# A change to a kernel

A Trainium2 kernel in raw Bass. Each change is traced through the code before it is run; then its result is given, and at the end why.

## The inputs

From the reference program:

~~~python
D_MODEL = 1024
BATCH = 1
SEQ = 512
DEPTH = 2
CHUNK = 64
QBLK = 128
POOL_WIDTH = D_MODEL
POOL_GROUPS = 4
POOL_GROUP = POOL_WIDTH // POOL_GROUPS
POOL_WINDOWS = (2, 4, 8, 16)
DIFF_QK_DIM = 128
DIFF_V_DIM = 2 * DIFF_QK_DIM
DIFF_HEADS = D_MODEL // DIFF_V_DIM
DIFF_QK_WIDTH = DIFF_HEADS * 2 * DIFF_QK_DIM
DIFF_V_WIDTH = DIFF_HEADS * DIFF_V_DIM
ROT_DIM = DIFF_QK_DIM // 4
ROPE_THETA = 500000.0
N_BRANCHES = 2
IN_WIDTH = POOL_WIDTH + 2 * DIFF_QK_WIDTH + DIFF_V_WIDTH + N_BRANCHES * D_MODEL
FFN_HIDDEN = -(-8 * D_MODEL // (3 * 256)) * 256
NORM_EPS = 1e-6
HEAD_DIM = 64
BRANCH_WIDTH = D_MODEL
N_BRANCH = 3
SSM_INNER = BRANCH_WIDTH
SSM_HEAD_DIM = 64
SSM_HEADS = SSM_INNER // SSM_HEAD_DIM
SSM_GROUPS = 4
SSM_HEADS_PER_GROUP = SSM_HEADS // SSM_GROUPS
SSM_STATE = 128
SSM_CONV_DIM = SSM_INNER + 2 * SSM_GROUPS * SSM_STATE
CONV_WIDTH = 4
SSD_CHUNK = 128
SWA_HEADS = BRANCH_WIDTH // HEAD_DIM
SWA_KV_HEADS = 4
SWA_GROUP = SWA_HEADS // SWA_KV_HEADS
def setup_inputs(seed=0):
    out = dict(first_inputs(seed))
    for name, value in second_inputs(seed + 1).items():
        if name != "x":
            out[name + "_2"] = value
    return out
def setup_inputs(seed=0):
    import zlib
    import numpy as np
    out = dict(_drawn_inputs(seed))
    spreads = {}
    factors = {'q_norm_g': 5.807,
     'k_norm_g': 5.933,
     'lam_k2': 4.165,
     'subln_g': 4.354,
     'pool_scale': 4.314,
     'norm2_g': 2.721,
     'conv_b_2': 41.787,
     'sinks_2': 64.0,
     'gate_bias_2': 15.19,
     'norm_w_2': 3.75,
     'd_skip_2': 64.0,
     'ssm_norm_w_2': 5.798,
     'f_bias_2': 64.0}
    for name, (base, spread) in spreads.items():
        noise = np.random.default_rng([zlib.crc32(name.encode()), seed]).standard_normal(out[name].shape)
        drawn = base * np.exp(spread * noise) if base else spread * noise
        out[name] = __import__('jax').numpy.asarray(drawn.astype(out[name].dtype))
    for name, factor in factors.items():
        out[name] = (out[name] * factor).astype(out[name].dtype)
    return out
~~~

## The kernel

This version passes the check below. Parts that the changes do not touch are left out, as marked.

~~~python
import math
from contextlib import ExitStack
import numpy as np
import concourse.bass as bass
from concourse import mybir
F32 = mybir.dt.float32
F32R = mybir.dt.float32r
I32 = mybir.dt.int32
ALU = mybir.AluOpType
ACT = mybir.ActivationFunctionType
AX = mybir.AxisListType
P = 128
D = 1024
S = 512
DEPTH = 2
KT = D // P
QB = S // P
FFN = 2816
FT = FFN // P
EPS = 1e-6
HEADS1 = 4
GROUPS = 4
UNITS = 16
WAVE = UNITS * P
W_POOL, W_POOLW, W_HEAD, W_OUT1, W_FFN, W_DOWN = 0, 8, 9, 25, 29, 51
# ... lines 26 to 28 left out
NWAVES = DEPTH * (N1 + N2)
P_N1, P_N2, P_PS, P_QG, P_KG, P_SUB, P_LAM, P_LINIT, P_LREST, NP1 = 0, 8, 16, 24, 25, 26, 28, 32, 33, 34
# ... lines 31 to 36 left out
FAR = 3.0e38
NEG = -1.0e30
# ... lines 39 to 44 stand in the diff
    c, k = divmod(u % UNITS, PAIRS)
    return 2 * c + k % 2, k // 2
# ... lines 47 to 68 left out
class Steps:
    def __init__(self, engine, sem, apart):
        self.engine, self.sem, self.apart, self.n, self.seen = engine, sem, apart, 0, 0
    def begin(self):
        assert self.seen == self.n
        self.apart(self.engine)
        self.engine.sem_clear(self.sem)
        self.n = self.seen = 0
    def __call__(self, instruction):
        instruction.then_inc(self.sem, 1)
        self.n += 1
    def done(self):
        self.engine.wait_ge(self.sem, self.n)
# ... lines 82 to 88 stand in the diff
            return stack.enter_context(nc.sbuf_tensor(name, shape, dt))
        def sem(name):
            return ctx.enter_context(nc.semaphore(name))
        psum = ctx.enter_context(nc.psum_tensor("banks", [P, 8, S], F32))
        def bank(n, m=1):
            return psum[:, n:n + m, :] if m > 1 else psum[:, n, :]
# ... lines 95 to 97 left out
        xhi = sb("xhi", [P, KT, S], F32R)
        xlo = sb("xlo", [P, KT, S], F32R)
        raw = [sb(f"raw{i}", [P, WAVE]) for i in range(2)]
# ... lines 101 to 107 left out
        wide_mask = sb("wide_mask", [P, C_C1 - C_WM2])
# ... lines 109 to 114 stand in the diff
            return wide_mask[:, S - w:S]
        big = ExitStack()
        yhi = sb("yhi", [P, KT, S], F32R, big)
        ylo = sb("ylo", [P, KT, S], F32R, big)
        merged = sb("merged", [P, KT, S], F32, big)
        sg = sb("sg", [P, KT, S], F32, big)
        mask_in = sg[:, 0, 0:P]
        t1 = ExitStack()
        pb = [sb(f"pb{i}", [P, 2, 16 + S], F32, t1) for i in range(3)]
# ... lines 124 to 138 left out
        second = ExitStack()
# ... lines 140 to 166 left out
        second.close()
        big.close()
        rot_k, swa_kv = q2[:, 3, :], v2[:, :, 128:256]
        swa_q, swa_v = (q2[:, 0:3, :], q3), (v2[:, :, 0:64], v2[:, :, 64:128])
# ... lines 171 to 176 stand in the diff
        ffn = ExitStack()
        hhi = sb("hhi", [P, FT, S], F32R, ffn)
        hlo = sb("hlo", [P, FT, S], F32R, ffn)
# ... lines 180 to 186 stand in the diff
        s_par_free = sem("s_par_free")
        raw_full = [sem(f"raw_full{i}") for i in range(2)]
        split = sem("split")
        wave_done = sem("wave_done")
        drained = [sem(f"drained{i}") for i in range(2)]
        act_own, dve_own = sem("act_own"), sem("dve_own")
        s_proj = [sem(f"projected_{b}") for b in "abc"]
        sems = {}
        def s(name):
            if name not in sems:
                sems[name] = sem(name)
            return sems[name]
        passed = {e.engine: sem("passed_" + n) for e, n in (
            (nc.tensor, "tensor"), (nc.scalar, "scalar"), (nc.vector, "vector"), (nc.gpsimd, "gpsimd"))}
        def apart(engine):
            engine.sem_inc(passed[engine.engine], 1)
# ... lines 203 to 213 stand in the diff
                for p in range(2):
                    sp.wait_ge(split, 2 * j + p - 1)
                    sp.dma_start(raw[p][:, :], weights[2 * j + p]).then_inc(raw_full[p], 16)
            sp.wait_ge(s("x_done"), 1)
            sp.dma_start(out, merged[:, :, :]).then_inc(s("stored"), 16)
            sp.wait_ge(s("stored"), 16)
        @block.gpsimd
        def _(pool):
            PART = WAVE // 4
            def split_wave(p, n):
                pool.wait_ge(raw_full[p], 8 * (n - p) + 16)
                apart(pool)
                def high(c):
                    w = slice(c * PART, (c + 1) * PART)
                    pool.tensor_scalar(whi[p][:, w], raw[p][:, w], 1.0, 1.0, ALU.mult, ALU.mult).then_inc(s("hi_written"), 1)
                def low(c):
                    w = slice(c * PART, (c + 1) * PART)
                    pool.wait_ge(s("hi_written"), 4 * n + c + 1)
                    return pool.tensor_tensor(wlo[p][:, w], raw[p][:, w], whi[p][:, w].bitcast(F32), ALU.subtract)
# ... lines 233 to 245 left out
        def _(pe):
            def start_wave(n, p, banks=True):
                pe.wait_ge(split, n + 1)
                if banks:
                    pe.wait_ge(drained[p], n - p + 2)
            def tile_product(dst, p, unit, hi, lo, ks, step=1, start=True, stop=True):
                for i, k in enumerate(ks):
                    w = slice((unit + i * step) * P, (unit + i * step + 1) * P)
                    last_k = i == len(ks) - 1
                    pe.matmul(dst, whi[p][:, w], hi[:, k, :], start=start and i == 0, stop=False)
                    pe.matmul(dst, whi[p][:, w], lo[:, k, :], start=False, stop=False)
                    mm = pe.matmul(dst, wlo[p][:, w], hi[:, k, :], start=False, stop=stop and last_k)
                return mm
            def wave_t(n, p, hi, lo, ready=None, first_bank=None, last_first=False):
                start_wave(n, p)
                first_bank = 2 * p if first_bank is None else first_bank
                if ready is None:
                    for f in range(2):
                        mm = tile_product(bank(first_bank + f), p, f * KT, hi, lo, range(KT))
                        if last_first and f == 0:
                            mm.then_inc(s("last_first"), 1)
                else:
                    for k in range(KT):
                        ready(k)
                        for f in range(2):
                            mm = tile_product(bank(first_bank + f), p, f * KT + k, hi, lo, [k],
                                              start=k == 0, stop=k == KT - 1)
                mm.then_inc(wave_done, 1)
# ... lines 274 to 299 left out
            def norm_sums(it, i, order):
                pe.wait_ge(s("norm_added"), 4 * it + i + 1)
                for b in range(QB):
                    mm = pe.matmul(psum[:, 4, b:b + 1], merged[:, order[i], b * P:(b + 1) * P], ones[:, 0:1],
                                   start=i == 0 and b == 0, stop=i == 3, skip_group_check=True)
                if i == 3:
                    mm.then_inc(s("norm_sums"), 1)
# ... lines 307 to 313 stand in the diff
                    if k % 2 == 0:
                        pe.wait_ge(s(name), 4 * L + k // 2 + 1)
                for i in range(4):
# ... lines 317 to 333 stand in the diff
                    pe.wait_ge(s("pooled"), 4 * L + g + 1)
                    if g >= 2:
                        pe.wait_ge(s("pool_read"), 4 * L + g - 1)
                    for f in range(2):
                        mm = tile_product(bank(4 + 2 * (g % 2) + f), 0, g * 4 + f * 2, yhi, ylo, (2 * g, 2 * g + 1))
# ... lines 339 to 341 left out
                mm.then_inc(wave_done, 1)
                pe.wait_ge(s_setup, 2)
                def tail(it, step):
                    if step == 0:
                        pe.wait_ge(s("o_added"), it + 1)
                        column_sums(psum[:, 4, 0:QB], sq4, [0]).then_inc(s("o_sums"), 1)
                    else:
                        pe.wait_ge(s("o_diag"), it + 1)
                        pe.matmul(bank(5), ones, sq4[:, 2, :], start=True, stop=True).then_inc(s("o_spread"), 1)
                def outputs_read(it):
                    pe.wait_ge(s("o_out"), it)
                def head(h, first):
# ... lines 354 to 432 left out
                    fill(1).then_inc(wave_done, 1)
                head(0, True)
# ... lines 435 to 445 stand in the diff
                    start_wave(base + W_DOWN + i, p, banks=False)
# ... lines 447 to 459 left out
                    mm.then_inc(wave_done, 1)
                down(0, 1, 2, start=True)
                pe.wait_ge(s("hidden"), FT * (L + 1))
                apart(pe)
                with pe.Fori(0, 4) as j:
                    down(2 * j + 1, 0, 4 * j + 4)
# ... lines 466 to 473 stand in the diff
                for p in range(2):
                    start_wave(base + p, p)
                    for k in range(KT):
                        if p == 0:
                            normed(L + 2 * DEPTH)(k)
                        mm = tile_product(bank(2 * p), p, k, xhi, xlo, [k], start=k == 0, stop=k == KT - 1)
                    mm.then_inc(wave_done, 1)
# ... lines 481 to 620 left out
                def swa_scores(k):
# ... lines 622 to 626 left out
                    r, hf = swa_unit(2 * k)
# ... lines 628 to 645 left out
                def swa_output(k):
                    g, m = divmod(k, SWA_PAIRS)
                    r, hf = swa_unit(2 * k)
# ... lines 649 to 795 left out
                output_waves(base + W_OUT2, 0, "merged2", L, L + 2 * DEPTH + 1, operand=(xhi, xlo))
            norm_spread(3 * DEPTH)
        @block.scalar
        def _(act):
# ... lines 800 to 805 stand in the diff
                        act.wait_ge(s("x_last"), output + 1)
                        act.activation(merged[:, t, :], x[:, t, :], ACT.Square).then_inc(s("last_squared"), 1)
                        act.wait_ge(s("x_pair"), 4 * it + i - 3)
                        act.activation(merged[:, t + 1, :], x[:, t + 1, :], ACT.Square).then_inc(s("norm_squared"), 1)
                        continue
# ... lines 811 to 834 stand in the diff
                act.activation(lamc[:, 2:4], psum[:, 4, 0:2], ACT.Exp).then_inc(s("lam_exp"), 1)
                act.wait_ge(s("phase1"), L + 1)
                apart(act)
                with act.Fori(0, HEADS1) as h:
                    it = L * HEADS1 + h
                    n = base + 4 * h + W_HEAD
                    for c, (b0, gain) in enumerate(((2, P_QG), (0, P_KG))):
                        act.wait_ge(wave_done, n + c + 1)
                        own.begin()
                        act.activation(sq4[:, 2 * c:2 * c + 2, :], bank(b0, 2), ACT.Square).then_inc(s("qk_squared"), 1)
# ... lines 845 to 860 left out
                    def turned_out(i):
                        act.wait_ge(s("turned1"), 4 * it + i + 1)
                        act.activation(at[:, 0:i + 1, i * P:(i + 1) * P],
                                       psum[:, 7, 0:(i + 1) * P].rearrange("p (j n) -> p j n", n=P),
                                       ACT.Copy).then_inc(s("turned_out1"), 1)
                    for i in range(QB):
# ... lines 867 to 869 left out
                        if i == 0:
                            act.wait_ge(wave_done, n + 3)
# ... lines 872 to 874 left out
                    act.activation(at[:, 0:2, :], bank(2, 2), ACT.Copy).then_inc(s("o_out"), 1)
                    act.wait_ge(s("o_out"), it + 1)
                    act.activation(sq4[:, 0:2, :], at[:, 0:2, :], ACT.Square).then_inc(s("o_squared"), 1)
                    act.wait_ge(wave_done, n + 4)
                    act.activation(qk[:, 0:2, :], bank(0, 2), ACT.Tanh, scale=0.5).then_inc(s("gate1"), 1)
# ... lines 880 to 888 stand in the diff
                        act.wait_ge(wave_done, n + 1)
# ... lines 890 to 896 stand in the diff
            act.dma_start(wide_mask[:, :], const[:, C_WM2:C_C1]).then_inc(s("rot2"), 16)
            with act.Fori(0, DEPTH) as L:
                base = L * N2 + DEPTH * N1
                act.wait_ge(s("x_out2"), L + 1)
                act.dma_start(par[:, 0:NP2], par2[L]).then_inc(s_par, 16)
                act.wait_ge(s_par, 16 * (L + DEPTH + 1))
# ... lines 903 to 1004 left out
                def swa_half_out(i):
# ... lines 1006 to 1009 left out
                    else:
                        act.wait_ge(wave_done, swa + w + 1)
# ... lines 1012 to 1015 left out
                    elif kind == "z":
                        act.activation(fox_y[g % 2][:, half, :], bank(b), ACT.Tanh, scale=0.5).then_inc(s("swa_z"), 1)
                    else:
                        f = 2 * g + half
# ... lines 1020 to 1026 stand in the diff
                act.wait_ge(wave_done, swa + 1)
                swa_kv_out(0, 2)
                swa_v_out(0)
                act.wait_ge(wave_done, swa + 2)
# ... lines 1031 to 1073 left out
                def half_out(w, half):
# ... lines 1075 to 1077 left out
                    else:
                        act.wait_ge(wave_done, n + 1)
# ... lines 1080 to 1082 left out
                    if kind == 0 and g < GROUPS:
                        act.activation(fox_y[g % 2][:, half, :], src, ACT.Tanh, scale=0.5).then_inc(s("fox_z"), 1)
# ... lines 1085 to 1088 left out
                    elif kind == 3:
                        act.activation(fox_v[to][:, 2 * half:2 * half + 2, :], src.rearrange("p (b n) -> p b n", b=2), ACT.Copy)\
                           .then_inc(drained[p], 1)
# ... lines 1092 to 1098 stand in the diff
                for k in range(STEPS):
# ... lines 1100 to 1115 left out
        def _(dve):
            own = Steps(dve, dve_own, apart)
            def rsqrt(b, n, scale):
                m, u, v, root = (psum[:, b, 64 + 16 * i:64 + 16 * i + n] for i in range(4))
                r = rstd[:, 0:n]
                own(dve.tensor_scalar(m, psum[:, b, 0:n], scale, EPS, ALU.mult, ALU.add))
                own.done()
                own(dve.tensor_scalar(r.bitcast(I32), m.bitcast(I32), -0.5, MAGIC, ALU.mult, ALU.add))
                for to in (r, r, root):
                    own.done()
                    own(dve.scalar_tensor_tensor(u, r, -0.5, m, ALU.mult, ALU.mult))
                    own.done()
                    own(dve.scalar_tensor_tensor(v, u, 1.0, r, ALU.mult, ALU.mult))
                    own.done()
                    own(dve.scalar_tensor_tensor(to, v, 1.5, r, ALU.add, ALU.mult))
                own.done()
                return root
            def diagonals(dst, root):
# ... lines 1134 to 1139 stand in the diff
                root = rsqrt(4, QB, 1.0 / D)
                diagonals(sg[:, 0, :], root).then_inc(s(name + "_diag"), 1)
                dve.wait_ge(s(name + "_spread"), it + 1)
                def low(t):
                    dve.wait_ge(s(name + "_hi"), KT * it + t + 1)
                    dve.tensor_tensor(xlo[:, t, :], merged[:, t, :], xhi[:, t, :].bitcast(F32), ALU.subtract)\
                       .then_inc(s(name + "_split"), 1)
                if last_norm(it):
                    for t in range(KT):
                        own(dve.scalar_tensor_tensor(merged[:, t, :], x[:, t, :], par[:, gain + t:gain + t + 1], bank(5),
                                                     ALU.mult, ALU.mult))
                    own.done()
                    return
                for t in range(KT):
                    dve.scalar_tensor_tensor(merged[:, t, :], x[:, t, :], par[:, gain + t:gain + t + 1], bank(5),
                                             ALU.mult, ALU.mult).then_inc(s(name + "_scaled"), 1)
                    if t >= 1:
                        dve.wait_ge(s(name + "_scaled"), KT * it + t)
                        low(t - 1)
                dve.wait_ge(s(name + "_scaled"), KT * it + KT)
                low(KT - 1)
            def add_squares(it, i, order):
                dve.wait_ge(s("norm_squared"), 4 * it + i + 1)
                dve.tensor_tensor(merged[:, order[i], :], merged[:, order[i], :], merged[:, order[i] + 1, :], ALU.add)\
                   .then_inc(s("norm_added"), 1)
            for first in drained:
# ... lines 1166 to 1184 stand in the diff
                                      ALU.mult, ALU.mult))
# ... lines 1186 to 1230 left out
                with dve.Fori(0, HEADS1) as h:
# ... lines 1232 to 1245 left out
                    root = rsqrt(6, 16, 1.0 / P)
# ... lines 1247 to 1255 left out
                    dve.nop().then_inc(s("k_ready"), 1)
# ... lines 1257 to 1263 stand in the diff
                    def combine(i):
# ... lines 1265 to 1272 left out
                        dve.scalar_tensor_tensor(pr[:, 0, w], pr[:, 0, w], rs[:, 2 * i:2 * i + 1], pr[:, 1, w],
                                                 ALU.mult, ALU.subtract).then_inc(s("weights1"), 1)
# ... lines 1275 to 1288 left out
                    root = rsqrt(4, QB, 1.0 / 256)
                    diagonals(sq4[:, 2, :], root).then_inc(s("o_diag"), 1)
# ... lines 1291 to 1295 left out
                    own(dve.tensor_tensor(merged[:, bass.ds(2 * h, 2), :], merged[:, bass.ds(2 * h, 2), :], at[:, 2:4, :], ALU.add))
                    own.done()
                    dve.nop().then_inc(s("head_done"), 1)
                    t = bass.ds(2 * h, 2)
# ... lines 1300 to 1311 stand in the diff
                            dve.wait_ge(s("last_squared"), output + 1)
                        else:
                            dve.tensor_tensor(x[:, t:t + 2, :], x[:, t:t + 2, :], bank(2 * p, 2), ALU.add)\
                               .then_inc(s("x_pair"), 1)
# ... lines 1316 to 1324 stand in the diff
                        dve.wait_ge(s("silu1"), m + 1)
                        own(dve.scalar_tensor_tensor(hg[:, p, :], hg[:, p, :], 1.0, bank(2 * p), ALU.add, ALU.mult))
                        own.done()
                        own(dve.scalar_tensor_tensor(hf[:, p, :], hg[:, p, :], 0.5, bank(2 * p + 1), ALU.mult, ALU.mult))
                        own.done()
                        dve.nop().then_inc(s("hid"), 1)
                        dve.nop().then_inc(drained[p], 2)
# ... lines 1332 to 1346 stand in the diff
            with dve.Fori(0, DEPTH) as L:
                base = L * N2 + DEPTH * N1
                dve.wait_ge(s_par, 16 * (L + DEPTH + 1))
                norm("norm", L + 2 * DEPTH, R_N)
# ... lines 1351 to 1356 left out
                for a, c in enumerate((R_DTB, R_FB)):
                    dve.wait_ge(wave_done, base + a + 1)
# ... lines 1359 to 1401 left out
                with dve.Fori(0, GROUPS) as g:
# ... lines 1403 to 1474 left out
                    def output(t):
# ... lines 1476 to 1503 left out
                    root = rsqrt(4, QB, 1.0 / 256)
# ... lines 1505 to 1531 left out
                def swa_rope(g, piece):
# ... lines 1533 to 1538 left out
                    dve.tensor_tensor(q, q, turned, ALU.add).then_inc(s("swa_roped"), 1)
                def swa_maxima(u):
# ... lines 1541 to 1547 stand in the diff
                                                     nsink[:, sink:sink + 1], ALU.add, ALU.min, st2[:, 1, c + b:c + b + 1]))
                    own.done()
# ... lines 1550 to 1562 left out
                def swa_use(i):
# ... lines 1564 to 1566 left out
                    elif kind == "z":
                        yg = fox_y[g % 2][:, half, :]
                        dve.wait_ge(s("swa_z"), 2 * (L * GROUPS + g) + half + 1)
                        dve.scalar_tensor_tensor(yg, yg, 1.0, bank(3 - i % 2), ALU.add, ALU.mult).then_inc(drained[w % 2], 1)
                def swa_gated(g):
                    yg = fox_y[g % 2]
                    p, count = swa_drained(SWA_HALVES.index((SWA_WAVES.index(("z", g)), "z", g, 1)))
                    dve.wait_ge(s("swa_outputs"), SWA_STEPS * L + SWA_PAIRS * (g + 1))
                    dve.wait_ge(drained[p], swa + count)
# ... lines 1576 to 1582 stand in the diff
                    swa_rope(0, piece)
# ... lines 1584 to 1615 left out
                def fox_maxima(u):
# ... lines 1617 to 1623 stand in the diff
                def fox_divide(u):
# ... lines 1625 to 1631 left out
                def fox_gate(g, half):
                    yg = fox_y[g % 2][:, half, :]
                    dve.wait_ge(s("fox_z"), 2 * (L * GROUPS + g) + half + 1)
                    dve.scalar_tensor_tensor(yg, yg, 1.0, bank(2 + half), ALU.add, ALU.mult).then_inc(drained[1], 1)
                def fox_gated(g):
                    yg = fox_y[g % 2]
                    dve.wait_ge(s("fox_outputs"), STEPS * L + PAIRS * (g + 1))
                    dve.wait_ge(drained[1], fox + 4 * g + 6)
# ... lines 1640 to 1646 stand in the diff
                for k in range(STEPS):
# ... lines 1648 to 1687 left out
def columns(v):
    return np.asarray(v).reshape(-1, P).T
# ... lines 1690 to 1697 left out
def halves(w):
    order = np.arange(w.shape[-1]).reshape(-1, 8, 16)[:, [0, 2, 1, 3, 4, 5, 6, 7]].reshape(-1)
# ... lines 1700 to 1754 left out
def params2(d):
# ... lines 1756 to 1760 left out
    for i in range(DEPTH):
        tables.append(np.concatenate([
# ... lines 1763 to 1769 left out
            columns(np.repeat(d["d_skip_2"][i], 64)),
            columns(d["ssm_norm_w_2"][i]),
# ... lines 1772 to 1777 stand in the diff
    c[:, C_ID:C_ID + P] = np.eye(P)
# ... lines 1779 to 1802 left out
def kernel(**inputs):
    import concourse.bacc as bacc
    from concourse.bass_utils import run_bass_kernel_spmd
    d = {name: np.asarray(value) for name, value in inputs.items()}
    waves = [w for i in range(DEPTH) for w in pack1(i, d)] + [w for i in range(DEPTH) for w in pack2(i, d)]
    arrays = {
        "weights": np.stack(waves),
# ... lines 1810 to 1815 stand in the diff
    args = [nc.dram_tensor(name, a.shape, F32, kind="ExternalInput").ap() for name, a in arrays.items()]
    out = nc.dram_tensor("out", (P, KT, S), F32, kind="ExternalOutput").ap()
    program(nc, *args, out)
    result = run_bass_kernel_spmd(nc, [arrays], core_ids=[0]).results[0]["out"]
    return np.asarray(result).transpose(1, 0, 2).reshape(D, S).T.reshape(1, S, D)
~~~

## The check

Each version is built for the chip and then run in the instruction-level simulator with its race detector on. The run must end, and the outputs must be finite and agree with the reference within bounds. A version can fail by a data race, a semaphore race, a deadlock, NaN or inf, wrong values, a read of memory that it has not written, or a refusal by the build. The simulator fills memory that was never written with NaN and refuses most reads of bytes that still belong to an earlier tile.

## Change 1, to the kernel above

~~~diff
--- before.py
+++ after.py
@@ -39,6 +39,8 @@
 MAGIC = 1597463007.0
 IN_ORDER = (0, 2, 4, 6)
 DOWN_ORDER = (4, 0, 2, 6)
+def tiles(order):
+    return [t + i for t in order for i in range(2)]
 PAIRS = 8
 STEPS = GROUPS * PAIRS
 def fox_unit(u):
@@ -82,7 +84,7 @@
         self.seen = self.n
     def done_before(self, last):
         self.engine.wait_ge(self.sem, self.n - last)
-def program(nc, weights, par1, par2, const, x_in, out, NWAVES=NWAVES):
+def program(nc, weights, par1, par2, const, norm_gains, x_in, out, NWAVES=NWAVES):
     ctx = ExitStack()
     with ctx:
         def sb(name, shape, dt=F32, stack=ctx):
@@ -109,6 +111,7 @@
         nsink = sb("nsink", [P, 64])
         rstd = sb("rstd", [P, 16])
         lamc = sb("lamc", [P, 64])
+        gains = sb("gains", [P, 64])
         ident = cst[:, C_ID:C_ID + P]
         ones = cst[:, C_ONE:C_ONE + P]
         def blocked(w):
@@ -171,6 +174,7 @@
         fox_q = (sg[:, 0:4, :], q2)
         fox_v = (sg[:, 4:6, :].rearrange("p a n -> p (a n)").rearrange("p (c n) -> p c n", c=QB), v2)
         fox_y = (yb2[:, 0:2, :], yb2[:, 2:4, :])
+        spread = sg[:, 7, :]
         cv = merged[:, 0:4, :]
         xdt = merged[:, 4:6, :].rearrange("p a n -> p (a n)").rearrange("p (c n) -> p c n", c=QB)
         dm = merged[:, 6:8, :]
@@ -180,7 +184,7 @@
         hg = sb("hg", [P, 2, S], F32, ffn)
         hf = sb("hf", [P, 2, S], F32, ffn)
         ffn.close()
-        s_x, s_const = sem("s_x"), sem("s_const")
+        s_x, s_const = [sem(f"s_x{i}") for i in range(2)], sem("s_const")
         s_masks, s_tables = sem("s_masks"), sem("s_tables")
         s_setup = sem("s_setup")
         s_par = sem("s_par")
@@ -203,11 +207,13 @@
         block = ctx.enter_context(nc.Block())
         @block.sync
         def _(sp):
-            sp.dma_start(x[:, :, :], x_in).then_inc(s_x, 16)
+            sp.dma_start(raw[0][:, :], weights[0]).then_inc(raw_full[0], 16)
+            sp.dma_start(gains[:, :], norm_gains).then_inc(s_x[0], 16)
+            for i, t in enumerate(DOWN_ORDER):
+                sp.dma_start(x[:, t:t + 2, :], x_in[:, t:t + 2, :]).then_inc(s_x[i // 2], 16)
             sp.dma_start(cst[:, :], const[:, 0:C_MT]).then_inc(s_const, 16)
+            sp.dma_start(raw[1][:, :], weights[1]).then_inc(raw_full[1], 16)
             sp.dma_start(mask_in, const[:, C_MT:C_WM1]).then_inc(s_masks, 16)
-            for p in range(2):
-                sp.dma_start(raw[p][:, :], weights[p]).then_inc(raw_full[p], 16)
             sp.dma_start(rot[:, :, :], const[:, C_C1:C_C2].rearrange("p (a n) -> p a n", a=2)).then_inc(s_tables, 16)
             sp.dma_start(wide_mask[:, 0:S], const[:, C_WM1:C_WM2]).then_inc(s_tables, 16)
             with sp.Fori(1, NWAVES // 2) as j:
@@ -307,7 +313,22 @@
             def norm_spread(it):
                 pe.wait_ge(s("norm_diag"), it + 1)
                 pe.matmul(bank(5), ones, sg[:, 0, :], start=True, stop=True).then_inc(s("norm_spread"), 1)
-            def output_waves(first, q, name, L, it, between=None, operand=(yhi, ylo)):
+            def raw_waves(it, n, p, order, between):
+                for w in range(2):
+                    start_wave(n + w, (p + w) % 2)
+                    for i, k in enumerate(order):
+                        if w == 0:
+                            pe.wait_ge(s("z_split"), KT * it + i + 1)
+                        for f in range(2):
+                            mm = tile_product(bank(2 * ((p + w) % 2) + f), (p + w) % 2, f * KT + k, xhi, xlo, [k],
+                                              start=i == 0, stop=i == KT - 1)
+                        if i == KT - 1:
+                            mm.then_inc(wave_done, 1)
+                        elif w == 1:
+                            mm.then_inc(s("z_read"), 1)
+                        if (w, i) in between:
+                            between[w, i]()
+            def output_waves(first, q, name, L, it, between=None, operand=(yhi, ylo), last=True):
                 def ready(k):
                     if between is not None and k in (1, 4):
                         between(k // 3)
@@ -317,17 +338,20 @@
                     wave_t(first + i, (q + i) % 2, *operand, ready if i == 0 else None, last_first=i == 3)
                     if i:
                         norm_sums(it, i - 1, IN_ORDER)
-                norm_sums(it, 3, IN_ORDER)
+                if last:
+                    norm_sums(it, 3, IN_ORDER)
             def normed(it):
                 return lambda k: pe.wait_ge(s("norm_split"), KT * it + k + 1)
             pe.wait_ge(s_const, 16)
-            for i in range(4):
-                norm_sums(0, i, IN_ORDER)
             with pe.Fori(0, DEPTH) as L:
                 base = L * N1
-                norm_spread(2 * L)
-                for g in range(4):
-                    wave_t(base + 2 * g, 0, xhi, xlo, normed(2 * L) if g == 0 else None)
+                def pool_sums(i):
+                    return lambda: norm_sums(2 * L, i, DOWN_ORDER)
+                raw_waves(2 * L, base, 0, tiles(DOWN_ORDER),
+                          {(0, 1): pool_sums(0), (0, 3): pool_sums(1), (0, 5): pool_sums(2), (0, 6): pool_sums(3),
+                           (1, 1): lambda: norm_spread(2 * L)})
+                for g in range(1, 4):
+                    wave_t(base + 2 * g, 0, xhi, xlo, normed(2 * L) if g == 1 else None)
                     wave_t(base + 2 * g + 1, 1, xhi, xlo)
                 start_wave(base + W_POOLW, 0, banks=False)
                 for g in range(4):
@@ -435,11 +459,13 @@
                 with pe.Fori(1, HEADS1) as h:
                     head(h, False)
                 outputs_read((L + 1) * HEADS1)
-                output_waves(base + W_OUT1, 1, "merged1", L, 2 * L + 1, lambda step: tail((L + 1) * HEADS1 - 1, step))
-                norm_spread(2 * L + 1)
-                wave_t(base + W_FFN, 1, xhi, xlo, normed(2 * L + 1))
-                wave_t(base + W_FFN + 1, 0, xhi, xlo)
-                with pe.Fori(1, FT // 2) as j:
+                output_waves(base + W_OUT1, 1, "merged1", L, 2 * L + 1, lambda step: tail((L + 1) * HEADS1 - 1, step),
+                             last=False)
+                raw_waves(2 * L + 1, base + W_FFN, 1, tiles(IN_ORDER),
+                          {(0, 3): lambda: norm_sums(2 * L + 1, 3, IN_ORDER), (0, 6): lambda: norm_spread(2 * L + 1)})
+                wave_t(base + W_FFN + 2, 1, xhi, xlo, normed(2 * L + 1))
+                wave_t(base + W_FFN + 3, 0, xhi, xlo)
+                with pe.Fori(2, FT // 2) as j:
                     wave_t(base + 2 * j + W_FFN, 1, xhi, xlo)
                     wave_t(base + 2 * j + W_FFN + 1, 0, xhi, xlo)
                 def down(i, p, k0, start=False, stop=False):
@@ -466,8 +492,8 @@
                     down(2 * j + 2, 1, 4 * j + 6)
                 down(9, 0, 20)
                 down(10, 1, 0, stop=True)
-                for i in range(4):
-                    norm_sums(2 * L + 2, i, DOWN_ORDER)
+            for i in range(4):
+                norm_sums(2 * DEPTH, i, DOWN_ORDER)
             with pe.Fori(0, DEPTH) as L:
                 base = L * N2 + DEPTH * N1
                 norm_spread(L + 2 * DEPTH)
@@ -800,6 +826,31 @@
             own = Steps(act, act_own, apart)
             def copy_hi(dst, src, name):
                 act.activation(dst, src, ACT.Copy).then_inc(s(name), 1)
+            def z_high(it, t):
+                act.activation(xhi[:, t, :], x[:, t, :], ACT.Copy, scale=gains[:, bass.ds(KT * it + t, 1)])\
+                   .then_inc(s("z_hi"), 1)
+            def raw_squares(it, order, output=None):
+                for i, t in enumerate(order):
+                    if output is not None and i == 3:
+                        act.wait_ge(s("x_last"), output + 1)
+                        act.activation(merged[:, t, :], x[:, t, :], ACT.Square).then_inc(s("last_squared"), 1)
+                        z_high(it, t)
+                        act.wait_ge(s("x_pair"), 4 * it + i - 3)
+                        act.activation(merged[:, t + 1, :], x[:, t + 1, :], ACT.Square).then_inc(s("norm_squared"), 1)
+                        z_high(it, t + 1)
+                        continue
+                    if isinstance(it, int):
+                        act.wait_ge(s_x[i // 2], 32 + 16 * (i < 2))
+                    else:
+                        act.wait_ge(s("x_pair"), 4 * it + i - 3)
+                    for f in range(2) if i < 3 else ():
+                        z_high(it, t + f)
+                    act.activation(merged[:, t:t + 2, :], x[:, t:t + 2, :], ACT.Square).then_inc(s("norm_squared"), 1)
+                    for f in range(2) if i == 3 else ():
+                        z_high(it, t + f)
+            def spread_out(it):
+                act.wait_ge(s("norm_spread"), it + 1)
+                act.activation(spread, bank(5), ACT.Copy).then_inc(s("spread_out"), 1)
             def squares(it, order, output=None):
                 for i, t in enumerate(order):
                     if output is not None and i == 3:
@@ -811,24 +862,32 @@
                     if not isinstance(it, int):
                         act.wait_ge(s("x_pair"), 4 * it + i - 3)
                     act.activation(merged[:, t:t + 2, :], x[:, t:t + 2, :], ACT.Square).then_inc(s("norm_squared"), 1)
-            def norm(name, it):
-                for t in range(KT):
-                    act.wait_ge(s(name + "_scaled"), KT * it + t + 1)
+            def norm(name, it, order=range(KT), second=None):
+                for i, t in enumerate(order):
+                    act.wait_ge(s(name + "_scaled"), KT * it + i + 1)
+                    if second is not None and i < KT - 1:
+                        act.wait_ge(s("z_read"), (KT - 1) * it + i + 1)
+                    elif second is not None:
+                        act.wait_ge(wave_done, second)
                     copy_hi(xhi[:, t, :], merged[:, t, :], name + "_hi")
-            act.wait_ge(s_x, 16)
-            squares(0, IN_ORDER)
+            raw_squares(0, DOWN_ORDER)
             with act.Fori(0, DEPTH) as L:
                 base = L * N1
                 act.wait_ge(s("x_out"), L + 1)
                 act.dma_start(par[:, 0:NP1], par1[L]).then_inc(s_par, 16)
                 act.wait_ge(s_par, 16 * (L + 1))
-                norm("norm", 2 * L)
+                spread_out(2 * L)
+                norm("norm", 2 * L, tiles(DOWN_ORDER), base + 2)
                 for g in range(4):
-                    act.wait_ge(wave_done, base + 2 * g + 1)
-                    act.wait_ge(s("pool_taken"), 4 * L + g + 1)
-                    act.activation(pb[0][:, :, 16:], bank(0, 2), ACT.Copy).then_inc(drained[0], 2)
-                    act.wait_ge(wave_done, base + 2 * g + 2)
-                    act.activation(sg[:, 2 * g:2 * g + 2, :], bank(2, 2), ACT.Tanh, scale=0.5).then_inc(drained[1], 2)
+                    if g:
+                        act.wait_ge(wave_done, base + 2 * g + 1)
+                        act.wait_ge(s("pool_taken"), 4 * L + g + 1)
+                        act.activation(pb[0][:, :, 16:], bank(0, 2), ACT.Copy).then_inc(drained[0], 2)
+                        act.wait_ge(wave_done, base + 2 * g + 2)
+                        act.activation(sg[:, 2 * g:2 * g + 2, :], bank(2, 2), ACT.Tanh, scale=0.5).then_inc(drained[1], 2)
+                    else:
+                        act.wait_ge(s("raw_scaled"), 3 * L + 1)
+                        act.activation(sg[:, 0:2, :], sg[:, 0:2, :], ACT.Tanh, scale=0.5)
                     act.wait_ge(s("pool_avg"), 4 * L + g + 1)
                     copy_hi(yhi[:, 2 * g:2 * g + 2, :], ppool[:, :, :], "pool_hi")
                 act.wait_ge(wave_done, base + W_HEAD)
@@ -880,9 +939,16 @@
                     act.wait_ge(s("head_done"), it + 1)
                     apart(act)
                     copy_hi(yhi[:, bass.ds(2 * h, 2), :], merged[:, bass.ds(2 * h, 2), :], "merged_hi")
-                squares(2 * L + 1, IN_ORDER, L)
-                norm("norm", 2 * L + 1)
-                with act.Fori(0, FT // 2) as j:
+                raw_squares(2 * L + 1, IN_ORDER, L)
+                spread_out(2 * L + 1)
+                norm("norm", 2 * L + 1, range(KT), base + W_FFN + 2)
+                for q, p in enumerate((1, 0)):
+                    m = FT * L + q
+                    act.wait_ge(s("raw_scaled"), 3 * L + q + 2)
+                    act.activation(hg[:, p, :], hf[:, p, :], ACT.Tanh, scale=0.5).then_inc(s("silu1"), 1)
+                    act.wait_ge(s("hid"), m + 1)
+                    copy_hi(hhi[:, q, :], hf[:, p, :], "hid_hi")
+                with act.Fori(1, FT // 2) as j:
                     for q, p in enumerate((1, 0)):
                         n = base + 2 * j + W_FFN + q
                         m = FT * L + 2 * j + q
@@ -890,7 +956,7 @@
                         act.activation(hg[:, p, :], bank(2 * p), ACT.Tanh, scale=0.5).then_inc(s("silu1"), 1)
                         act.wait_ge(s("hid"), m + 1)
                         copy_hi(hhi[:, 2 * j + q, :], hf[:, p, :], "hid_hi")
-                squares(2 * L + 2, DOWN_ORDER)
+                raw_squares(2 * L + 2, DOWN_ORDER)
             act.wait_ge(s("x_out"), DEPTH + 1)
             act.dma_start(rot[:, :, :], const[:, C_C2:C_KEEP].rearrange("p (a n) -> p a n", a=2)).then_inc(s("rot2"), 16)
             act.dma_start(keep[:, :], const[0:16, C_KEEP:C_KEEP + S]).then_inc(s("rot2"), 16)
@@ -1020,7 +1086,7 @@
                         act.activation(sg[:, f, :], bank(b), ACT.Tanh, scale=0.5, bias=par[:, R_GB + 8 + f:R_GB + 9 + f])\
                            .then_inc(drained[w % 2], 1)
                 def swa_y_hi(g):
-                    act.wait_ge(s("swa_gated"), L * GROUPS + g + 1)
+                    act.wait_ge(s("y_gated"), 2 * L * GROUPS + g + 1)
                     copy_hi(yhi[:, 2 * g:2 * g + 2, :], fox_y[g % 2], "swa_hi")
                 act.wait_ge(s_proj[0], L + 1)
                 apart(act)
@@ -1092,7 +1158,7 @@
                     else:
                         act.activation(fox_q[to][:, 2 * kind - 2 + half, :], src, ACT.Copy).then_inc(drained[p], 1)
                 def fox_y_hi(g):
-                    act.wait_ge(s("fox_gated"), L * GROUPS + g + 1)
+                    act.wait_ge(s("y_gated"), (2 * L + 1) * GROUPS + g + 1)
                     copy_hi(yhi[:, 2 * g:2 * g + 2, :], fox_y[g % 2], "fox_hi")
                 fox_expo(0)
                 fox_expo(1)
@@ -1134,6 +1200,29 @@
                 return dve.tensor_tensor(dst.rearrange("p (b t) -> p b t", t=P),
                                          ident[:, None, :].to_broadcast([P, QB, P]),
                                          root[:, :, None].to_broadcast([P, QB, P]), ALU.mult)
+            def z_low(it, i, t):
+                dve.wait_ge(s("z_hi"), KT * it + i + 1)
+                dve.scalar_tensor_tensor(xlo[:, t, :], x[:, t, :], gains[:, bass.ds(KT * it + t, 1)],
+                                         xhi[:, t, :].bitcast(F32), ALU.mult, ALU.subtract).then_inc(s("z_split"), 1)
+            def raw_norm(it, order, between):
+                own.begin()
+                dve.wait_ge(s("norm_sums"), it + 1)
+                root = rsqrt(4, QB, 1.0 / D)
+                diagonals(sg[:, 0, :], root).then_inc(s("norm_diag"), 1)
+                dve.wait_ge(s("spread_out"), it + 1)
+                def low(i):
+                    t = order[i]
+                    dve.wait_ge(s("norm_hi"), KT * it + i + 1)
+                    dve.tensor_tensor(xlo[:, t, :], merged[:, t, :], xhi[:, t, :].bitcast(F32), ALU.subtract)\
+                       .then_inc(s("norm_split"), 1)
+                for i, t in enumerate(order):
+                    dve.scalar_tensor_tensor(merged[:, t, :], x[:, t, :], gains[:, bass.ds(KT * it + t, 1)], bank(5),
+                                             ALU.mult, ALU.mult).then_inc(s("norm_scaled"), 1)
+                    if i >= 1:
+                        low(i - 1)
+                    if i in between:
+                        between[i]()
+                low(KT - 1)
             def norm(name, it, gain):
                 own.begin()
                 dve.wait_ge(s(name + "_sums"), it + 1)
@@ -1166,19 +1255,36 @@
                 dve.sem_inc(first, 2)
             for first in (s("x_out"), s("x_out2"), s("pool_taken"), s("swa_read"), s("fox_read")):
                 dve.sem_inc(first, 1)
-            for i in range(4):
-                add_squares(0, i, IN_ORDER)
+            dve.wait_ge(s_x[0], 48)
+            for i, t in enumerate(DOWN_ORDER):
+                if i == 2:
+                    dve.wait_ge(s_x[1], 32)
+                for f in range(2):
+                    z_low(0, 2 * i + f, t + f)
+                add_squares(0, i, DOWN_ORDER)
             dve.wait_ge(s_const, 16)
             dve.tensor_copy(identr[:, :], ident).then_inc(s_setup, 1)
             dve.wait_ge(s_masks, 16)
             dve.tensor_copy(seg_mask[:, :], mask_in).then_inc(s_setup, 1)
             with dve.Fori(0, DEPTH) as L:
                 base = L * N1
-                dve.wait_ge(s_par, 16 * (L + 1))
-                norm("norm", 2 * L, P_N1)
+                def first_pool():
+                    dve.wait_ge(wave_done, base + 1)
+                    dve.wait_ge(s("pool_taken"), 4 * L + 1)
+                    dve.tensor_tensor(pb[0][:, :, 16:], bank(0, 2), spread[:, None, :].to_broadcast([P, 2, S]), ALU.mult)\
+                       .then_inc(drained[0], 2)
+                def first_gate():
+                    dve.wait_ge(wave_done, base + 2)
+                    own(dve.tensor_tensor(sg[:, 0:2, :], bank(2, 2), spread[:, None, :].to_broadcast([P, 2, S]), ALU.mult))
+                    own.done()
+                    dve.nop().then_inc(s("raw_scaled"), 1)
+                    dve.nop().then_inc(drained[1], 2)
+                raw_norm(2 * L, tiles(DOWN_ORDER), {3: first_pool})
                 own.begin()
+                first_gate()
                 for i in range(3):
                     own(dve.memset(pb[i][:, :, 0:16], 0.0))
+                dve.wait_ge(s_par, 16 * (L + 1))
                 own(dve.tensor_scalar(par[:, P_PS:P_PS + 8], par[:, P_PS:P_PS + 8], 0.5, None, ALU.mult))
                 own(dve.tensor_tensor(lamc[:, 0:2], par[:, P_LAM:P_LAM + 4:2], par[:, P_LAM + 1:P_LAM + 4:2], ALU.mult))
                 own(dve.tensor_scalar(par[:, P_SUB:P_SUB + 2], par[:, P_SUB:P_SUB + 2], par[:, P_LREST:P_LREST + 1], 0.5,
@@ -1257,7 +1363,7 @@
                     def maxi(u):
                         i, c = divmod(u, 2)
                         dve.wait_ge(s("scores1"), 8 * it + u + 1)
-                        dve.nop().then_inc(s("scores_seen"), 1)
+                        dve.nop().then_inc(passed[dve.engine], 1)
                         sc = psum[:, 4 + u % 3, 0:(i + 1) * P]
                         dve.tensor_tensor_reduce(sc, sc, blocked((i + 1) * P), rqs[:, 4 * c + i:4 * c + i + 1], FAR,
                                                  ALU.add, ALU.min, nm[:, u:u + 1]).then_inc(s("max1"), 1)
@@ -1300,12 +1406,14 @@
                     dve.wait_ge(s("merged_hi"), it + 1)
                     dve.tensor_tensor(ylo[:, t, :], merged[:, t, :], yhi[:, t, :].bitcast(F32), ALU.subtract)\
                        .then_inc(s("merged1"), 1)
-                def residual(first, q, it, output):
+                def residual(first, q, it, output, raw=False):
                     for i, t in enumerate(IN_ORDER):
                         p = (q + i) % 2
                         if i == 3:
                             dve.wait_ge(s("last_first"), output + 1)
                             dve.tensor_tensor(x[:, t, :], x[:, t, :], bank(2 * p), ALU.add).then_inc(s("x_last"), 1)
+                            if raw:
+                                z_low(it, 2 * i, t)
                         dve.wait_ge(wave_done, first + i + 1)
                         if i == 3:
                             dve.tensor_tensor(x[:, t + 1, :], x[:, t + 1, :], bank(2 * p + 1), ALU.add).then_inc(s("x_pair"), 1)
@@ -1316,9 +1424,32 @@
                         dve.wait_ge(s("x_pair"), 4 * it + i - 3)
                         dve.nop().then_inc(drained[p], 2)
                         add_squares(it, i, IN_ORDER)
-                residual(base + W_OUT1, 1, 2 * L + 1, L)
-                norm("norm", 2 * L + 1, P_N2)
-                with dve.Fori(0, FT // 2) as j:
+                        if raw:
+                            for f in range(2) if i < 3 else (1,):
+                                z_low(it, 2 * i + f, t + f)
+                residual(base + W_OUT1, 1, 2 * L + 1, L, raw=True)
+                up = sg[:, 5:7, :]
+                def first_hidden(q, p):
+                    dve.wait_ge(wave_done, base + W_FFN + q + 1)
+                    dve.tensor_tensor(hf[:, p, :], bank(2 * p), spread, ALU.mult).then_inc(s("raw_scaled"), 1)
+                    own(dve.tensor_tensor(up[:, p, :], bank(2 * p + 1), spread, ALU.mult))
+                    dve.wait_ge(s("raw_scaled"), 3 * L + q + 2)
+                    own.done()
+                    dve.nop().then_inc(drained[p], 2)
+                raw_norm(2 * L + 1, range(KT), {3: lambda: first_hidden(0, 1)})
+                first_hidden(1, 0)
+                for q, p in enumerate((1, 0)):
+                    m = FT * L + q
+                    dve.wait_ge(s("silu1"), m + 1)
+                    own(dve.scalar_tensor_tensor(hg[:, p, :], hg[:, p, :], 1.0, hf[:, p, :], ALU.add, ALU.mult))
+                    own.done()
+                    own(dve.scalar_tensor_tensor(hf[:, p, :], hg[:, p, :], 0.5, up[:, p, :], ALU.mult, ALU.mult))
+                    own.done()
+                    dve.nop().then_inc(s("hid"), 1)
+                    dve.wait_ge(s("hid_hi"), m + 1)
+                    dve.tensor_tensor(hlo[:, q, :], hf[:, p, :], hhi[:, q, :].bitcast(F32), ALU.subtract)\
+                       .then_inc(s("hidden"), 1)
+                with dve.Fori(1, FT // 2) as j:
                     for q, p in enumerate((1, 0)):
                         m = FT * L + 2 * j + q
                         own.begin()
@@ -1332,15 +1463,28 @@
                         dve.wait_ge(s("hid_hi"), m + 1)
                         dve.tensor_tensor(hlo[:, 2 * j + q, :], hf[:, p, :], hhi[:, 2 * j + q, :].bitcast(F32),
                                           ALU.subtract).then_inc(s("hidden"), 1)
+                it = 2 * L + 2
+                def z_pair(i):
+                    for f in range(2):
+                        z_low(it, 2 * i + f, DOWN_ORDER[i] + f)
                 for i, t in enumerate(DOWN_ORDER):
                     if i < 3:
                         dve.wait_ge(s("down_pair"), 3 * L + i + 1)
                     else:
                         dve.wait_ge(wave_done, base + N1)
                     dve.tensor_tensor(x[:, t:t + 2, :], x[:, t:t + 2, :], bank(t, 2), ALU.add).then_inc(s("x_pair"), 1)
-                    add_squares(2 * L + 2, i, DOWN_ORDER)
-                dve.nop().then_inc(drained[0], 10)
-                dve.nop().then_inc(drained[1], 12)
+                    if i == 0:
+                        z_pair(0)
+                    elif i < 3:
+                        add_squares(it, i - 1, DOWN_ORDER)
+                        z_pair(i)
+                    if i == 2:
+                        dve.wait_ge(s("x_pair"), 4 * it - 1)
+                        dve.nop().then_inc(drained[0], 10)
+                        dve.nop().then_inc(drained[1], 12)
+                add_squares(it, 2, DOWN_ORDER)
+                add_squares(it, 3, DOWN_ORDER)
+                z_pair(3)
                 dve.nop().then_inc(s("x_out"), 1)
             dve.wait_ge(s("rot2"), 48)
             apart(dve)
@@ -1541,7 +1685,7 @@
                     g, c = u // 8, 2 * (u % 8)
                     sink = 4 * g + swa_unit(u)[0]
                     dve.wait_ge(s("swa_scores"), 2 * SWA_STEPS * L + u + 1)
-                    dve.nop().then_inc(s("scores_seen"), 1)
+                    dve.nop().then_inc(passed[dve.engine], 1)
                     for b, (lo, hi) in enumerate(swa_columns(u)):
                         sc = psum[:, 4 + u % 3, lo:hi]
                         own(dve.tensor_tensor_reduce(sc, sc, wide_mask[:, WM_SWA + 256 - (hi - lo):WM_SWA + 256], -0.125,
@@ -1576,7 +1720,7 @@
                     own(dve.scalar_tensor_tensor(yg, yg, 0.5, bank(0, 2), ALU.mult, ALU.mult))
                     own.done()
                     dve.nop().then_inc(s("swa_read"), 1)
-                    dve.nop().then_inc(s("swa_gated"), 1)
+                    dve.nop().then_inc(s("y_gated"), 1)
                 own.begin()
                 own(dve.tensor_scalar(nsink[:, 0:16], par[:, R_SINK:R_SINK + 16], -1.0, None, ALU.mult))
                 for piece in range(3):
@@ -1617,7 +1761,7 @@
                     w = (fox_unit(u)[1] + 1) * P
                     c = u % UNITS
                     dve.wait_ge(s("fox_scores"), 2 * STEPS * L + u + 1)
-                    dve.nop().then_inc(s("scores_seen"), 1)
+                    dve.nop().then_inc(passed[dve.engine], 1)
                     sc = psum[:, 4 + u % 3, 0:w]
                     dve.tensor_tensor_reduce(sc, sc, blocked(w), -0.125, FAR, ALU.add, ALU.min,
                                              st2[:, 1, c:c + 1]).then_inc(s("fox_max"), 1)
@@ -1640,7 +1784,7 @@
                     own(dve.scalar_tensor_tensor(yg, yg, 0.5, bank(0, 2), ALU.mult, ALU.mult))
                     own.done()
                     dve.nop().then_inc(s("fox_read"), 1)
-                    dve.nop().then_inc(s("fox_gated"), 1)
+                    dve.nop().then_inc(s("y_gated"), 1)
                 fox_pick(0)
                 fox_maxima(0)
                 fox_maxima(1)
@@ -1772,6 +1916,12 @@
             np.broadcast_to(d["sinks_2"][i][None], (P, 16)),
             columns(d["final_norm_w_2"])], 1))
     return np.stack(tables)
+def norm_gains(d):
+    out = np.zeros((P, 64), np.float32)
+    stages = [d[name][i] for i in range(DEPTH) for name in ("norm1_g", "norm2_g")] + [d["norm_w_2"][i] for i in range(DEPTH)]
+    for i, gain in enumerate(stages):
+        out[:, KT * i:KT * i + KT] = columns(gain)
+    return out
 def consts():
     c = np.zeros((P, NC_), np.float32)
     row, col = np.arange(P)[:, None], np.arange(P)[None]
@@ -1810,6 +1960,7 @@
         "par1": params1(d),
         "par2": params2(d),
         "const": consts(),
+        "norm_gains": norm_gains(d),
         "x_in": np.ascontiguousarray(d["x"][0].T.reshape(KT, P, S).transpose(1, 0, 2)),
     }
     nc = bacc.Bacc("TRN2", target_bir_lowering=False, num_devices=1, dynamic_dma_scratch_size=1024)
~~~

### Trace

1. The hunks, in the diff's order.
- `tiles(order)` expands (4,0,2,6) to 4,5,0,1,2,3,6,7. New input `norm_gains`, buffer `gains` [P,64] fp32, alias `spread = sg[:, 7, :]`.
- `s_x` becomes two semaphores, and the first DMAs are reordered and split per tile pair.
- PE: `raw_waves` puts two waves on unnormalised x times gain, with banks 0 to 3, `z_split`, `z_read` and `wave_done`. `output_waves` gains `last`. The pool loop starts at g=1, the FFN loop at j=2, and the final `norm_sums` leave the layer loop.
- ACT: `z_high`, `raw_squares`, `spread_out`, and a `norm` with an order and a `second` gate.
- DVE: `z_low`, `raw_norm`, `first_pool`, `first_gate`, `first_hidden`, and a new down tail.
- `scores_seen` becomes `passed[...]`; `swa_gated` and `fox_gated` become `y_gated`.

2. Start-up loads. `gains` and the pairs t=4 and t=0 raise `s_x[0]` to 48; t=2 and t=6 raise `s_x[1]` to 32. ACT waits `32 + 16 * (i < 2)`, so 48, 48, 32, 32. DVE waits 48, then 32 at i=2. Each wait is for the full total, so no partial DMA count can meet it, and `gains` is written before its first read.

3. Does the raw pair reach PE in the right order? ACT's `z_high` runs in `tiles(DOWN_ORDER)` for it=0, DVE's `z_low(it, i, t)` waits `KT * it + i + 1`, and PE takes `enumerate(order)` with `z_split` `KT * it + i + 1`. At it=0, i=2 is tile 0 on all three. At it=1 `tiles(IN_ORDER)` is 0..7 on all three. The last trip, it=4, writes `gains` columns 32..39, inside 64. The counts agree.

4. Can PE, ACT and DVE block each other at it=2L? PE calls `norm_sums` at (0,1), (0,3), (0,5), (0,6), finishes wave 0, and waits for `norm_diag` at (1,1). DVE reaches `norm_diag` needing only `norm_sums`. ACT's `norm` then needs `z_read` 7*it+1 and up, given by PE in wave 1, and `second = base + 2` for its last tile. `first_pool` waits `wave_done` base+1, already given by wave 0. No cycle appears. At it=2L+1 the sums come at (0,3) and the spread at (0,6), both after DVE can supply them.

5. Are the banks kept apart? Bank 5 is read by ACT in `spread_out`, and DVE reads it only after `dve.wait_ge(s("spread_out"), it + 1)`. At a layer change `drained[0]` rises by 10 only after `x_pair` 4*it-1, which is three pairs read: banks 4,5, then 0,1, then 2,3. At it=2 that is 7 = 4+3, so PE's wave 0 into banks 0,1 is ordered. The Trainium skill's PSUM page makes a same-bank overlap of two engines an error; these two places avoid it.

6. Does `spread` survive until used? For the pool it is read by `first_pool` and `first_gate`. ACT overwrites `sg[:, 6:8]` at g=3, after `raw_scaled` 3L+1, which follows `own.done()` of `first_gate`. `raw_scaled` has three increments per layer (one gate, two hidden) and its waits are 3L+1, 3L+2, 3L+3. These close.

7. `big.close()` precedes the `ffn` allocation, so `hhi`/`hlo` may share bytes with `merged` and `sg`. The first hidden writes follow all of `raw_norm`, whose `low(KT - 1)` waits the last `norm_hi`, and `up` and `spread` are read on DVE before the later `hlo` writes issue. The exact placement depends on lines left out; nothing printed is broken.

8. The normalised operand at it=2L. `raw_norm(2 * L, tiles(DOWN_ORDER), ...)` and ACT's `norm("norm", 2 * L, tiles(DOWN_ORDER), base + 2)` rewrite `xhi`/`xlo` in the order 4,5,0,1,2,3,6,7, raising `norm_split` once per tile. The consumer is `wave_t(base + 2 * g, 0, xhi, xlo, normed(2 * L) if g == 1 else None)`. Inside, `for k in range(KT): ready(k)` goes in natural order, and `normed` waits `KT * it + k + 1`. Is the count for k the count for tile k?

9. For L=0: k=0 waits 1, but tile 0 is the third split. k=1 waits 2, tile 1 is fourth. k=2 waits 3, tile 2 is fifth. k=3 waits 4, tile 3 is sixth. k=4 waits 5, tile 4 was first, which is enough; k=5, 6 and 7 are also covered. So four of the waits are too low on their own.

10. Does another wait cover them? `start_wave(base + 2, 0)` waits `drained[0]` >= base+4, whose last increments come from `first_pool`. DVE runs that at i=3, after `low(2)`, so tiles 4, 5, 0 are split by then and k=0 is covered. Tile 1 is `low(3)`, issued only after the scaling of i=4, later than `first_pool`. Nothing in `start_wave` (`split` from the pool engine) follows it. PE's `wave_done` base+2 and `z_read` order ACT's writes after wave 1, not before wave 2.

11. So at k=1 PE holds `norm_split` >= 2 and `drained[0]`, while ACT's `copy_hi(xhi[:, 1, :], ...)` and DVE's `low(3)` on `xlo[:, 1, :]` need not have run. Tiles 2 and 3 have the same gap: waits 3 and 4, needs 5 and 6. An early read takes raw z in place of the normalised tile. L=1 repeats this at it=2 (waits 18, 19, 20 against needs 20, 21, 22). At it=2L+1 the order is `range(KT)`, so that FFN wave is correct.

12. The remaining places. `y_gated` waits 2LG+g+1 and (2L+1)G+g+1 fit increments by one engine, four then four. `passed` has no printed wait. Register-held `gains` columns as scalar operands: the Trainium skill does not say they are refused.

13. Weighing: the unordered reads of `xhi`/`xlo` tiles 1 to 3 by wave base+2 exist on every schedule as missing order, from the first layer on. Wrong values would be only the consequence of a bad interleaving. The forecast is that the race detector reports PE's read against ACT's or DVE's write.

Verdict before the run: it fails with a data race (chance of passing: 5 in 100).

### Result

The version failed with a data race.

~~~text
RaceCondition: Single-core race (core 0)
READ(xhi) without proper synchronization with prior op WRITE(xhi) which is Activation instruction #18, but this READ is only synchronized with Activation instructions through #17.
Prior Instruction I-7453 : ACT Activation wait:S[z_read]>=R[Activation_tmp_7450] out=[dt.float32r@xhi_set+512:[[4096, 128], [1, 512]]] in=[dt.float32@merged_set+512:[[4096, 128], [1, 512]], 0, 1, 0] func=ActivationFunctionType.Copy  update:S[norm_hi]++1
Current Instruction I-378 :  PE Matmult wait:S[norm_split]>=R[PE_tmp_217] out=[dt.float32@banks_set:[[4096, 128], [1, 512]]] in=[dt.float32r@xhi_set+512:[[4096, 128], [1, 512]], dt.float32r@whi0_set+128:[[2048, 128], [1, 128]]] start_tensor_calc=False stop_tensor_calc=False tile_size=(128, 128) tile_position=(0, 0) 
~~~

## Trying a fix

Steps 8 to 11 found this fault. In the message, PE's I-378 reads `xhi` at offset 512, tile 1, behind `norm_split`; its prior write is ACT's I-7453, the `norm_hi` copy gated by `z_read`. The wait must count each tile's place in `tiles(DOWN_ORDER)`.

~~~diff
--- before.py
+++ after.py
@@ -341,6 +341,6 @@
                 if last:
                     norm_sums(it, 3, IN_ORDER)
-            def normed(it):
-                return lambda k: pe.wait_ge(s("norm_split"), KT * it + k + 1)
+            def normed(it, order=range(KT)):
+                return lambda k: pe.wait_ge(s("norm_split"), KT * it + order.index(k) + 1)
             pe.wait_ge(s_const, 16)
             with pe.Fori(0, DEPTH) as L:
@@ -352,5 +352,5 @@
                            (1, 1): lambda: norm_spread(2 * L)})
                 for g in range(1, 4):
-                    wave_t(base + 2 * g, 0, xhi, xlo, normed(2 * L) if g == 1 else None)
+                    wave_t(base + 2 * g, 0, xhi, xlo, normed(2 * L, tiles(DOWN_ORDER)) if g == 1 else None)
                     wave_t(base + 2 * g + 1, 1, xhi, xlo)
                 start_wave(base + W_POOLW, 0, banks=False)
~~~

For k = 0 to 7 the waits at L=0 become 3, 4, 5, 6, 1, 2, 7, 8, so each follows its own tile's split, and through `norm_hi` ACT's copy. The default order keeps the other callers. No cycle appears: the raw waves PE has finished already gave every `z_read` and `wave_done` that ACT needs. The remaining risk is a second race hidden behind the first, in lines left out. Chance of passing: 80 in 100.

The patched version passed the check.

The patched version passed, which bears out the cause in the simulator; it was not run on a chip. The patch cures the fault and adds only the missing order: waits 3 to 6 for k = 0 to 3, of which `drained[0]` already implied the first. The raw waves and `DOWN_ORDER` stay as the change made them. "The wait must count" is too strong: a wait for any count from the tile's place up to `KT * it + KT` would also do. Writers put back to `range(KT)` would need new `z_read` gates as well, as long as wave 1 of `raw_waves` raises `z_read` in the order of `tiles(DOWN_ORDER)`.

## Why change 1 failed

The deciding rule comes from the code: a wait on a count proves a tile only if it is at least the tile's place in the writer's order. Before the change both went through `range(KT)`, so split k was tile k. The Trainium skill's architecture page says engines are ordered only through semaphores, so a chip could read raw z; that is not run.

The trace in hindsight. Steps 8 to 11 decided it. Their counts hold: waits 2, 3, 4 against splits 4, 5, 6, and 18, 19, 20 against 20, 21, 22 at it=2.

Step 3 is false in "The last trip, it=4, writes `gains` columns 32..39": `z_high` and `z_low` read those columns. Step 4 is loose in "At it=2L+1 the sums come at (0,3)": only `norm_sums` index 3 does; indices 0 to 2 run in `output_waves`.

Step 7 rested on left-out allocation lines. Its "The first hidden writes follow all of `raw_norm`" holds for `hhi` and `hlo` but is false for `hf`, which is also allocated after `big.close()`: `first_hidden(0, 1)` writes `hf[:, 1, :]` inside `raw_norm`, at i=3. The patched version keeps the code behind the doubts of steps 4 to 7 and 12, and passed, so they raise no error in the simulator.

To carry over. When a change reorders the tiles that a counting semaphore announces, list every wait on that count and check tile by tile that the reader's k-th wait implies its own tile; credit other waits, such as a bank release, only for the tiles whose writes are ordered before the increments that those waits count.
